# A change to a kernel

A Trainium2 kernel in raw Bass. Each change is traced through the code before it is run; then its result is given, and at the end why.

## The inputs

From the reference program:

~~~python
D_MODEL = 1024
BATCH = 1
SEQ = 256
DEPTH = 1
CONV_DIM = D_MODEL
CONV_KERNEL = 31
SSM_EXPAND = 2
SSM_DIM = SSM_EXPAND * D_MODEL
SSM_HEAD_DIM = 64
SSM_HEADS = SSM_DIM // SSM_HEAD_DIM
SSM_GROUPS = 4
SSM_STATE = 128
SSM_CONV = 4
SSM_CHUNK = 128
SSM_BC = 2 * SSM_GROUPS * SSM_STATE
FFN_DIM = 2816
FFN_CONV = 3
DN_ALPHA = (2 * DEPTH) ** 0.25
DN_BETA = (8 * DEPTH) ** -0.25
LN_EPS = 1e-5
RMS_EPS = 1e-5
IN_SIZES = (2 * CONV_DIM, SSM_DIM, SSM_DIM + SSM_BC, SSM_HEADS, D_MODEL, D_MODEL)
IN_DIM = sum(IN_SIZES)
MOBA_HEADS = 8
MOBA_HEAD_DIM = 64
MOBA_BLOCK = 256
MOBA_TOPK = 3
MOBA_Q_CHUNK = 64
DIFF_HEADS = 4
DIFF_HEAD_DIM = 64
ATTN_Q_BLOCK = 128
ROPE_THETA = 10000.0
N_GROUPS = 4
EXPERTS_PER_GROUP = 8
N_EXPERTS = N_GROUPS * EXPERTS_PER_GROUP
EXPERT_TOPK = 2
D_EXPERT = 512
NORM_EPS = 1e-6
NEG_INF = -1e30
MOBA_WIDTH = MOBA_HEADS * MOBA_HEAD_DIM
DIFF_QK_WIDTH = DIFF_HEADS * 2 * DIFF_HEAD_DIM
DIFF_V_WIDTH = DIFF_HEADS * 2 * DIFF_HEAD_DIM
def setup_inputs(seed=0):
    out = dict(first_inputs(seed))
    for name, value in second_inputs(seed + 1).items():
        if name != "x":
            out[name + "_2"] = value
    return out
def setup_inputs(seed=0):
    import zlib
    import numpy as np
    out = dict(_drawn_inputs(seed))
    spreads = {}
    factors = {'conv_dw_b': 6.866,
     'conv_ln_g': 5.606,
     'conv_ln_b': 8.0,
     'ssm_conv_b': 8.0,
     'ssm_d': 8.0,
     'ssm_norm_w': 3.841,
     'ffn_dw_b': 6.535,
     'b_ada_2': 2.769,
     'norm1_g_2': 8.0,
     'lambda_q1_2': 6.506,
     'lambda_k1_2': 5.391,
     'lambda_k2_2': 5.193,
     'diff_subln_g_2': 8.0,
     'norm2_g_2': 4.307,
     'b_group_2': 6.414,
     'b_expert_2': 8.0,
     'final_g_2': 2.947}
    for name, (base, spread) in spreads.items():
        noise = np.random.default_rng([zlib.crc32(name.encode()), seed]).standard_normal(out[name].shape)
        drawn = base * np.exp(spread * noise) if base else spread * noise
        out[name] = jnp.asarray(drawn.astype(out[name].dtype))
    for name, factor in factors.items():
        out[name] = (out[name] * factor).astype(out[name].dtype)
    return out
~~~

## The kernel

This version passes the check below. Parts that the changes do not touch are left out, as marked.

~~~python
from contextlib import ExitStack
import concourse.bass as bass
from concourse import mybir
P = 128
F32 = mybir.dt.float32
I32 = mybir.dt.int32
ALU = mybir.AluOpType
ACT = mybir.ActivationFunctionType
AX_X = mybir.AxisListType.X
ds = bass.ds
T = 256
TT = T // P
D = 1024
KD = D // P
CK = 31
SSM = 2048
KS = SSM // P
H = 32
HD = SSM // H
# ... lines 20 to 22 left out
FF = 2816
KF = FF // P
QK = 512
E_ = 32
EG = 4
EP = E_ // EG
DE = 512
CAP = 64
ALPHA = 2.0 ** 0.25
LN_EPS = 1e-5
# ... lines 33 to 36 left out
NB = 4
C_GLU, C_Z, C_XBC, C_DT, C_GA = 0, 2048, 4096, 7168, 7200
PARAMS = [("ln_in_g", 8), ("ln_in_b", 8), ("conv_w", 8 * CK), ("conv_b", 8), ("conv_ln_g", 8), ("conv_ln_b", 8),
          ("ssm_w", KX * 4), ("ssm_b", KX), ("ssm_d", KS), ("ssm_norm", KS), ("ln1_g", 8), ("ln1_b", 8),
          ("ffn_w", 2 * KF * 3), ("ffn_b", 2 * KF), ("ln2_g", 8), ("ln2_b", 8), ("b_ada", 48),
          ("norm1_g", 8), ("norm2_g", 8), ("subln_g", 1),
# ... lines 43 to 49 stand in the diff
        out[name] = (at, n)
        at += n
# ... lines 52 to 66 left out
TILE = tile_order()
# ... lines 68 to 76 left out
def program(nc, x, params, consts, final_rows, c_rows, w_in, w_conv_out, w_ssm_out, w_o, w_up, w_down, w_ada, w_in2, w_pm, w_pd, w_out2,
            w_route, w_gate_e, w_up_e, w_down_e, out):
    with ExitStack() as ctx:
        def sb(name, n, dt=F32):
            return ctx.enter_context(nc.sbuf_tensor(name, [P, n], dt))
        def sem(name):
            return ctx.enter_context(nc.semaphore(name))
        def v3(ap, b):
            return ap.rearrange("p (a b) -> p a b", b=b)
        par_t, con_t = sb("par", NPAR), sb("con", NCON)
        def par(name, a=0, n=None):
            o, w = PAR[name]
            return par_t[:, o + a:o + a + (w - a if n is None else n)]
        def con(name):
            o, w = CON[name]
            return con_t[:, o:o + w]
        def par_at(name, j):
            return par_t[:, ds(j + PAR[name][0], 1)]
        ident, upper, before, ones, swap_m = (con(n) for n in ("ident", "upper", "before", "ones", "swap"))
# ... lines 96 to 102 left out
        hT_t, resid_t, sc1_t, sc2_t = sb("hT", KD * T), sb("resid", KD * T), sb("scratch1", KD * T), sb("scratch2", KD * T)
        hT, resid, scr1, scr2 = v3(hT_t[:], T), v3(resid_t[:], T), v3(sc1_t[:], T), v3(sc2_t[:], T)
# ... lines 105 to 107 left out
        at = [0]
# ... lines 109 to 119 left out
        x_tok, conv_o, glu_v, xbcT, zs, gates, yz = (v3(x_tok, D), v3(conv_t, T), v3(glu_v, T + CK - 1), v3(xbc_t, T),
                                                     v3(z_t, T), v3(ga_t, T), v3(yz_t, T))
        at[0] = 0
# ... lines 123 to 129 stand in the diff
        ssm_sq = v3(region[:, 0:KS * T], T)
        c_act = arena[:, 3 * SLOT:3 * SLOT + D]
        half_t = v3(sc1_t[:, 0:1024], 512)
        sig_t = v3(sc2_t[:, 0:512], T)
        act_t = v3(region[:], T)
        at[0] = 0
        qk = v3(carve(region, 4 * 4 * T), T)
        vm = v3(carve(region, TT * QK), QK)
        at[0] = 4 * SLOT
# ... lines 139 to 149 left out
        at[0] = 0
# ... lines 151 to 160 left out
        at[0] = 0
# ... lines 162 to 167 left out
        at[0] = 0
        dtr, dtx, dte, dta, dts, eal = (carve(small, n) for n in (64, 64, 64, 64, 64, 32))
        mod = carve(small, 48)
        lam = carve(small, 4)
# ... lines 172 to 178 stand in the diff
        rt = sb("rt", 640)
        wexp, rank = sb("wexp", TT * E_), sb("rank", TT * E_)
        at[0] = 0
        def rcarve(n, w=None):
            r = carve(rt, n)
# ... lines 184 to 189 stand in the diff
        r_ghot, r_exp, r_prod = rcarve(TT * EG, EG), rcarve(TT * EG), rcarve(TT * E_)
        r_el, r_el2, r_hot1, r_hot2, r_wx = (rcarve(TT * EP, EP) for _ in range(5))
        r_top, r_tmp, r_m1, r_m2, r_e2, r_gs, r_w1, r_w2 = (rcarve(TT) for _ in range(8))
        cnt_f, cnt_i = sb("cnt_f", 1), sb("cnt_i", 1, I32)
        bank = [ctx.enter_context(nc.psum_tensor(f"bank{b}", [P, 512], F32)) for b in range(8)]
        sems = {}
        def sem_(name):
            if name not in sems:
                sems[name] = sem(name)
            return sems[name]
# ... lines 200 to 203 left out
        up_in, down_in = ([sem(f"{n}_in{e}") for e in range(2)] for n in ("up", "down"))
        tile_done = sem("tile_done")
# ... lines 206 to 211 left out
            def do(self, ins):
                ins.then_inc(self.sm, 1)
                self.n = self.n + 1
                self.eng.wait_ge(self.sm, self.n)
# ... lines 216 to 225 left out
        def wait_read(eng, n, turn=0):
            eng.wait_ge(tile_read[n % NB], n // NB + 2 + turn)
        def wait_all_read(eng, name):
            for n in {n % NB: n for n in tiles_of(name)}.values():
                wait_read(eng, n)
        def wait_tile(eng, name, t, turn=0):
            eng.wait_ge(tile_done, TILE[name, t] + 1 + NB * turn)
            return bank[TILE[name, t] % NB]
        def norm_count(p):
            return ("cn", "n1", "n2", "r1", "r2").index(p) + 1
        def read_sem(name, t):
            return tile_read[TILE[name, t] % NB]
# ... lines 238 to 260 left out
        def _(sp):
# ... lines 262 to 268 left out
                    return (tile_done, TILE[name, u // 2] + 1) if u % 2 else (sem_("down_unit"), u // 2 + 1)
# ... lines 270 to 322 left out
            def load_expert(slot, arrival, w, e, pair):
                src = w[:, ds(pair * 2 + e, 1), :].rearrange("p e n -> p (e n)")
# ... lines 325 to 373 left out
            for c in range(TT):
                for half in range(2):
                    sp.wait_ge(sem_("out_ready"), 2 * c + half + 1)
                    sp.dma_start(out[c * P:(c + 1) * P, half * 512:(half + 1) * 512],
                                 out_t[:, c, half * 512:(half + 1) * 512]).then_inc(out_written, 16)
            sp.wait_ge(out_written, 64)
# ... lines 380 to 387 stand in the diff
                    pool.wait_ge(sem_("state_done"), g - 1)
                nc.gpsimd.tensor_tensor(
                    xds[:, g % 2, :].rearrange("p (h d) -> p h d", h=8),
                    xdt[:, 0, g * 512:(g + 1) * 512].rearrange("p (h d) -> p h d", h=8),
# ... lines 392 to 405 stand in the diff
                nc.gpsimd.tensor_tensor(yz[:, 2 * t:2 * t + 2, :], yz[:, 2 * t:2 * t + 2, :], zs[:, 2 * t:2 * t + 2, :],
                                        ALU.mult).then_inc(sem_("yz_ready"), 1)
            def ffn_product(t, turn=0):
                pool.wait_ge(sem_("silu_gate"), t + 1 + 4 * turn)
# ... lines 410 to 417 left out
            for c in range(TT):
                pool.wait_ge(sem_("part_ready"), c + 1)
                nc.gpsimd.tensor_tensor(hrest[:, c, :], hrest[:, c, :], hpart[0][:, c, :],
                                        ALU.subtract).then_inc(sem_("rest_ready"), 1)
            for c in range(TT):
                pool.wait_ge(sem_("part_ready"), TT + c + 1)
                nc.gpsimd.tensor_tensor(hpart[2][:, c, :], hrest[:, c, :], hpart[1][:, c, :],
                                        ALU.subtract).then_inc(sem_("rest_ready"), 1)
        @block.tensor
        def _(pe):
            mm, tr = nc.tensor.matmul, nc.tensor.transpose
            def open_tile(name, t, turn=0):
                n = TILE[name, t]
                pe.wait_ge(tile_read[n % NB], n // NB + 1 + turn)
                return bank[n % NB]
            def have(name, u, turn=0):
# ... lines 434 to 452 stand in the diff
                    tile(name, 2 * u + j, turn, KD, lambda k, m: w[:, k, m, j * P:(j + 1) * P], src,
                         None if j else ready)
            def stage(name, units, unit, src):
# ... lines 456 to 476 stand in the diff
            for c in range(TT):
                pe.wait_ge(sem_("xn_ready"), c + 1)
                for t in range(4):
                    b = v3((bank[TILE["h", t] % NB] if c else open_tile("h", t))[:], T)
# ... lines 481 to 483 left out
                    if c:
                        last.then_inc(tile_done, 1)
# ... lines 486 to 497 left out
            with pe.Fori(0, 2) as i:
                for u in (2, 3):
                    unit_512("xbc", u, hT, i)
            pe.wait_ge(sem_("a_ready"), 1)
# ... lines 502 to 509 stand in the diff
                for j in range(4):
                    if t < 8:
                        src = xbcT[:, (t % 4) * 4 + j, (t // 4) * P:(t // 4 + 1) * P]
                    else:
# ... lines 514 to 527 stand in the diff
                if hf == 0:
                    if g:
                        pe.wait_ge(sem_("mt_ready"), 2 * rnd)
# ... lines 531 to 537 left out
                    if g:
# ... lines 539 to 546 stand in the diff
                    n = 2 * rnd + c
                    pe.wait_ge(sem_("mt_ready"), n + 1)
                    if c == 1:
                        pe.wait_ge(sem_("ce_ready"), rnd + 1)
                        pe.wait_ge(sem_("state_ready"), g + 1)
                    for j in range(4):
                        h, o = g * 8 + hf * 4 + j, (j % 2) * HD
                        dst = b[o:o + HD, j // 2, c * P:(c + 1) * P]
                        last = mm(dst, xdt[:, c, h * HD:(h + 1) * HD], ein[:, n % 2, j * P:(j + 1) * P],
                                  start=True, stop=c == 0)
                        if c == 1:
                            last = mm(dst, state[:, g % 2, (hf * 4 + j) * HD:(hf * 4 + j + 1) * HD],
                                      cexp[:, hf, j * P:(j + 1) * P], start=False, stop=True)
# ... lines 560 to 583 stand in the diff
                for u in range(2, 4):
                    unit_halves("up", u, hT, i)
            unit_halves("up", 10, hT)
            for t in range(4):
# ... lines 588 to 600 stand in the diff
                b = open_tile("swap", t)
                wait_read(pe, TILE["qk", t])
                mm(b[:], swap_m, raw[t], start=True, stop=True).then_inc(tile_done, 1)
            for t in range(4):
                swap(t)
            for u in range(2):
                w = v3(have("v", u)[:], 512)
                for c in range(TT):
# ... lines 609 to 611 left out
                    last.then_inc(tile_done, 1)
# ... lines 613 to 653 left out
            for a in range(16):
# ... lines 655 to 659 left out
                def some(k0, k1):
# ... lines 661 to 663 left out
                    if m and k1 == KD:
                        last.then_inc(tile_done, 1)
# ... lines 666 to 671 left out
            for name, src, ready, n in (("proj_m", om, "o_read", 8), ("proj_d", od, "on_ready", 4)):
                pe.wait_ge(sem_(ready), n)
                w = v3(have(name, 0)[:], D)
                for t in range(4):
# ... lines 676 to 682 stand in the diff
                mm(bank[4 + half][:, 0:512], ones, g2_diag[:, half * 512:(half + 1) * 512], start=True,
# ... lines 684 to 753 left out
            def down(v):
# ... lines 755 to 762 left out
            def spread(r, v):
                pe.wait_ge(sem_("oute_ready"), v * 2 + 4)
                pe.wait_ge(sem_("selT_ready"), v + 1)
                for q in range(4):
                    c, half = q // 2, q % 2
# ... lines 768 to 794 left out
        def _(act):
            f = nc.scalar.activation
# ... lines 797 to 803 stand in the diff
                        f(scr2[:, 2 * q:2 * q + 2, :], src[:, 2 * q:2 * q + 2, :], ACT.Square).then_inc(sem_(p + "_sq"), 1)
                act.wait_ge(sem_("norm_var"), norm_count(p))
                f(stat[:, T:2 * T], stat[:, 0:T], ACT.Sqrt).then_inc(sem_("norm_std"), 1)
                if p == "r1":
# ... lines 808 to 817 stand in the diff
            act.wait_ge(params_in, 16)
            for t in (0, 2):
                b = wait_tile(act, "h", t)
                for m in range(2):
# ... lines 822 to 826 left out
                    else:
                        ins.then_inc(read_sem("h", t), 1)
            wait_all_read(act, "h")
            f(resid_t[:], hT_t[:], ACT.Copy, scale=ALPHA).then_inc(sem_("resid_ready"), 1)
# ... lines 831 to 838 left out
            with act.Fori(0, 3) as i:
                for t in range(4):
                    wait_read(act, TILE["xbc", t], i)
# ... lines 842 to 848 left out
                            ins.then_inc(sem_("xbc_ready"), 1)
# ... lines 850 to 855 stand in the diff
                    wait_read(act, TILE["glu", t - 4])
                f(stat[:, (t % 4) * T:(t % 4 + 1) * T], b[:, T:2 * T], ACT.Tanh, scale=0.5).then_inc(sem_("tanh_ready"), 1)
            def read_whole(name, t):
                b = wait_tile(act, name, t)
                dst, func, scale = (z_t, ACT.Silu, 1.0) if name == "z" else (ga_t, ACT.Tanh, 0.5)
                f(dst[:, t * 512:(t + 1) * 512], b[:], func, scale=scale).then_inc(read_sem(name, t), 1)
# ... lines 862 to 864 left out
            f(btok, b[:], ACT.Copy).then_inc(read_sem("xtok", 8), 1)
            for rnd, (name, u) in enumerate(ROUNDS):
                g, hf = rnd // 2, rnd % 2
# ... lines 868 to 870 left out
                        act.wait_ge(tile_done, TILE["ssd", rnd - 3] + 1)
                    f(state[:, g % 2, :], bank[7][:], ACT.Copy).then_inc(sem_("state_ready"), 1)
                for c in range(TT):
                    n = 2 * rnd + c
                    if c == 1:
                        act.wait_ge(sem_("seg_done"), n + 1)
                        if g:
                            act.wait_ge(tile_done, TILE["ssd", rnd - 2] + 1)
                        f(cexp[:, hf, :], bank[5][:], ACT.Exp).then_inc(sem_("cexp_done"), 1)
                    act.wait_ge(sem_("seg_masked"), n + 1)
# ... lines 881 to 886 left out
            for g in range(G):
                act.wait_ge(tile_done, TILE["ssd", 7] + 1)
                act.wait_ge(sem_("yz_ready"), 2 * g + 2)
                f(ssm_sq[:, 4 * g:4 * g + 4, :], yz[:, 4 * g:4 * g + 4, :], ACT.Square).then_inc(sem_("ysq_ready"), 1)
            for t in range(4, 6):
                read_whole("gate", t)
            act.wait_ge(sem_("yvar_ready"), 2)
# ... lines 894 to 901 stand in the diff
            f(c_act, c_act, ACT.Silu).then_inc(sem_("c_ready"), 1)
            def silu_gate(t, turn=0):
                act.wait_ge(sem_("ffn_conv"), t + 1 + 4 * turn)
                if t >= 2:
                    act.wait_ge(sem_("act_ready"), t - 1 + 4 * turn)
                f(sig_t[:, t % 2, :], half_t[:, t % 2, 0:T], ACT.Silu).then_inc(sem_("silu_gate"), 1)
            for t in range(4):
                silu_gate(t)
            with act.Fori(0, 4) as i:
                for t in range(4, 8):
# ... lines 912 to 918 stand in the diff
                b = wait_tile(act, "qk", t)
                f(raw[t], b[:], ACT.Copy).then_inc(read_sem("qk", t), 1)
            for t in range(4):
                b = wait_tile(act, "v", t)
                f((vm if t < 2 else vd)[:, t % 2, :], b[:], ACT.Copy).then_inc(read_sem("v", t), 1)
# ... lines 924 to 929 left out
            def move(a):
# ... lines 931 to 938 left out
                dst = om[:, a // 2, :] if a < 8 else od[:, n - 8, :]
# ... lines 940 to 961 left out
            act.wait_ge(sem_("norm_ssq"), norm_count("r2"))
            def read_h(c):
                dst = hrest[:, c, :].rearrange("p (m i) -> p m i", m=KD)
# ... lines 965 to 1020 left out
            f(oute[:, 0, :], r_tok[:, 0, :], ACT.Square, accum_out=ssum[:, 0:1]).then_inc(sem_("out_sq"), 1)
# ... lines 1022 to 1024 left out
        def _(dve):
            V = nc.vector
            own = Own(dve, dve_step)
            do = own.do
            stt, ts, tt = V.scalar_tensor_tensor, V.tensor_scalar, V.tensor_tensor
            def bc(ap, n):
                return ap.unsqueeze(1).to_broadcast([P, n, T])
# ... lines 1032 to 1053 stand in the diff
                dve.wait_ge(x_in[c], 16)
                for half in range(2):
                    do(V.bn_stats(x_part[:, 12 * c + 6 * half:12 * c + 6 * half + 6],
                                  x_tok[:, c, half * 512:(half + 1) * 512]))
# ... lines 1058 to 1084 left out
            with dve.Fori(0, 3) as i:
                own.turns(i, 28, 3)
                for t in range(4):
                    b = wait_tile(dve, "xbc", t, i)
                    for m in range(2):
                        j = i * 8 + (2 * t + m)
                        src = b[:, m * T:(m + 1) * T].unsqueeze(1)
                        do(ts(xbcT[:, ds(j, 1), :], src, par_at("ssm_w", j * 4 + 3), None, ALU.mult))
                        for s in range(1, 4):
                            ins = stt(xbcT[:, ds(j, 1), s:T], src[:, :, 0:T - s], par_at("ssm_w", j * 4 + (3 - s)),
                                      xbcT[:, ds(j, 1), s:T], ALU.mult, ALU.add)
                            if m == 1 and s == 3:
                                ins.then_inc(read_sem("xbc", t), 1)
                            else:
                                do(ins)
# ... lines 1100 to 1105 stand in the diff
                dve.wait_ge(sem_("tanh_ready"), t + 1)
                stt(glu_v[:, t, CK - 1:], stat[:, (t % 4) * T:(t % 4 + 1) * T], 1.0, b[:, 0:T], ALU.add,
                    ALU.mult).then_inc(read_sem("glu", t), 1)
            for t in range(4):
                glu(t)
            for t in range(8):
                b = wait_tile(dve, "xtok", t)
                c, q = t // 4, t % 4
                tt(xdt[:, c, q * 512:(q + 1) * 512].rearrange("p (h d) -> p h d", h=8),
                   b[:].rearrange("p (h d) -> p h d", h=8),
                   dtr[:, c * H + q * 8:c * H + (q + 1) * 8].unsqueeze(2).to_broadcast([P, 8, HD]),
                   ALU.mult).then_inc(read_sem("xtok", t), 1)
# ... lines 1118 to 1122 left out
                       ALU.add).then_inc(sem_("tap"), 1)
            def taps(a, b):
                with dve.Fori(a, b) as i:
                    for k in range(KD):
                        dve.wait_ge(sem_("tap"), i * KD + (k - KD + 1))
                        stt(conv_o[:, k, :], glu_v[:, k, ds(i, T)], par_at("conv_w", i + k * CK), conv_o[:, k, :],
                            ALU.mult, ALU.add).then_inc(sem_("tap"), 1)
            def mask_step(rnd, c):
                n, g, hf = 2 * rnd + c, rnd // 2, rnd % 2
                dve.wait_ge(sem_("seg_done"), n + 1)
# ... lines 1133 to 1135 left out
                    dve.wait_ge(*((tile_done, TILE["ssd", rnd - 1] + 1) if c else (sem_("y_half"), rnd)))
# ... lines 1137 to 1141 left out
                        ins.then_inc(sem_("seg_masked"), 1)
                    else:
                        do(ins)
            def decay_step(rnd, c):
                n, g, hf = 2 * rnd + c, rnd // 2, rnd % 2
# ... lines 1147 to 1155 left out
            def skip(t):
                b = wait_tile(dve, "ssd", t)
                for m in range(2):
# ... lines 1159 to 1162 left out
                    else:
                        ins.then_inc(read_sem("ssd", t), 1)
            for rnd, (name, u) in enumerate(ROUNDS):
# ... lines 1166 to 1169 left out
                if name == "glu":
                    glu(2 * u)
                    glu(2 * u + 1)
                elif rnd == 2:
                    first_tap()
                    taps(1, 3)
# ... lines 1176 to 1182 stand in the diff
                   ALU.add).then_inc(sem_("yvar_ready"), 1)
            dve.wait_ge(sem_("ystd_ready"), 1)
            do(V.reciprocal(stat[:], stat[:]))
            dve.wait_ge(sem_("ysq_ready"), 4)
            dve.wait_ge(sem_("yz_ready"), 8)
            for j in range(KS):
                g = j // 4
                stt(yz[:, j, :], yz[:, j, :], par("ssm_norm", j, 1), stat[:, g * T:(g + 1) * T], ALU.mult,
                    ALU.mult).then_inc(sem_("yn_ready"), 1)
            taps(22, CK)
            def open_gate(name, t, first):
# ... lines 1194 to 1205 stand in the diff
                wait_read(dve, TILE["conv_out", t])
                wait_read(dve, TILE["ssm_out", t])
# ... lines 1208 to 1218 stand in the diff
                if t >= 2:
                    dve.wait_ge(sem_("act_ready"), t - 1 + 4 * turn)
                for step in range(3):
                    for m in range(2):
                        ch = turn * 4 + (t + m * KF)
                        src, dst = b[:, m * T:(m + 1) * T], half_t[:, t % 2, m * T:(m + 1) * T]
# ... lines 1225 to 1231 left out
                dve.sem_inc(read_sem("up", t), 1)
                dve.sem_inc(sem_("ffn_conv"), 1)
            def ada_sum(i, turn=0):
                dve.wait_ge(sem_(f"ada_in{i % 2}"), turn * 16 + (i // 2 + 1) * 16)
                w = v3(expert[4 + i % 2], D)
# ... lines 1237 to 1243 stand in the diff
                ffn_conv(t)
                if t % 2:
# ... lines 1246 to 1253 left out
            for t in (20, 21):
                ffn_conv(t)
# ... lines 1256 to 1268 stand in the diff
            dve.wait_ge(sem_("ada_summed"), 48)
            do(tt(mod, mod, par("b_ada"), ALU.add))
            dve.sem_inc(sem_("mod_ready"), 1)
# ... lines 1272 to 1274 left out
            do(ts(par("subln_g"), par("subln_g"), 1.0 - LAM_INIT, None, ALU.mult))
            for q, (a, b) in enumerate((("lam_q1", "lam_k1"), ("lam_q2", "lam_k2"))):
# ... lines 1277 to 1283 stand in the diff
                if a >= 2:
                    dve.wait_ge(sem_("exped"), 2 * (a - 1))
                stt(srow[:, r, :], bank[4 + r][:], 0.125, con("att_mask"), ALU.mult, ALU.add).then_inc(sem_("masked"), 1)
# ... lines 1287 to 1309 left out
            cos, sin = bc(con("cos"), 2), bc(con("sin"), 2)
            for t in range(8):
                b = wait_tile(dve, "swap", t)
                dst = qk[:, 2 * t:2 * t + 2, :]
# ... lines 1314 to 1374 left out
            def first_of_max(src, n, hot, top, tmp):
                place = con("place")[:, 0:n].unsqueeze(1).to_broadcast([P, TT, n])
# ... lines 1377 to 1432 left out
            def add_spread(v):
                for q in range(4):
                    dve.wait_ge(sem_("spread_done"), v * 4 + (q + 1))
                    dve.wait_ge(sem_("y_added"), v * 4 + (q + 1))
                    part = r_tok[:, q // 2, (q % 2) * 512:(q % 2 + 1) * 512]
# ... lines 1438 to 1498 left out
def kernel(**inputs):
# ... lines 1500 to 1506 left out
    def taps(w):
        return np.reshape(w.T, (-1, P, w.shape[0])).transpose(1, 0, 2).reshape(P, -1)
# ... lines 1509 to 1533 left out
    tables = {
        "ident": np.eye(P, dtype=f32), "upper": (i[:, None] <= i[None, :]).astype(f32),
        "before": (i[:, None] < i[None, :]).astype(f32), "ones": np.ones((P, P), f32), "swap": swap,
        "ssm_mask": np.where(i[None, :] >= i[:, None], f32(0), f32(NEG)), "att_mask": att,
# ... lines 1538 to 1543 stand in the diff
              "c_rows": np.ascontiguousarray(every(a["c_2"])), "x": a["x"][0]}
# ... lines 1545 to 1557 left out
~~~

## The check

Each version is built for the chip and then run in the instruction-level simulator with its race detector on. The run must end, and the outputs must be finite and agree with the reference within bounds. A version can fail by a data race, a semaphore race, a deadlock, NaN or inf, wrong values, a read of memory that it has not written, or a refusal by the build. The simulator fills memory that was never written with NaN and refuses most reads of bytes that still belong to an earlier tile. The race detector takes semaphore waits and drains, with what follows from them, as order. Queue order serves between TensorE's matmuls and transposes, except in the row-tile case below; on another engine it does not order a compute instruction's write after an earlier compute instruction's read, whatever the distance. It also counts as data races, when nothing orders them, two engines on one PSUM bank and 32-partition quadrant, reads included; two matmuls from different row tiles of one tiling mode into one bank and quadrant; and two Pool instructions in which different Q7 cores both read or both write the same 16 partitions, the cores being counted from each operand's start partition. A wait on an engine's compute instruction covers its earlier compute instructions. Most reads of SBUF or PSUM bytes last written under another tensor's name are refused, padding included.

## Change 1, to the kernel above

~~~diff
--- before.py
+++ after.py
@@ -43,7 +43,7 @@
           ("dt_bias", H), ("a_log", H), ("b_route", EG + E_), ("lam_q1", 64), ("lam_q2", 64), ("lam_k1", 64),
           ("lam_k2", 64)]
 CONSTS = [("ident", P), ("upper", P), ("before", P), ("ones", P), ("swap", P), ("ssm_mask", P), ("att_mask", 2 * T),
-          ("cos", T), ("sin", T), ("slot", CAP), ("place", EP)]
+          ("cos", T), ("sin", T), ("slot", CAP), ("place", EP), ("seg_pick", 16)]
 def offsets(table):
     at, out = 0, {}
     for name, n in table:
@@ -123,7 +123,7 @@
         xdt = v3(carve(region, TT * SSM), SSM)
         btok = carve(region, G * P)
         xds = v3(carve(region, 2 * 8 * HD), 8 * HD)
-        abc = v3(sc1_t[:, 0:1024], 512)
+        seg_rows = v3(sc1_t[:, 0:512], T)
         ein = v3(sc1_t[:, 1024:2048], 512)
         cexp = v3(sc2_t[:, 0:1024], 512)
         state = v3(sc2_t[:, 1024:2048], 512)
@@ -172,7 +172,7 @@
         dstate = carve(small, 32)
         assert at[0] <= 448
         gs1, gs2, g1h = sb("gs1", 8), sb("gs2", 8), sb("g1h", 8)
-        acs = sb("acs", 64)
+        acs, acs_twice = sb("acs", 64), sb("acs_twice", 128)
         lamp = sb("lamp", 128)
         mx, ssum, rsum = sb("mx", 4), sb("ssum", 4), sb("rsum", 4)
         lg = sb("lg", TT * (EG + E_))
@@ -184,6 +184,7 @@
             return r if w is None else v3(r, w)
         x_part, x_stat = rt[:, 0:12 * TT], rt[:, 12 * TT:14 * TT]
         dt_rows = rt[:, 14 * TT:14 * TT + T]
+        acs_rows = rt[:, 512:640]
         logit_rows = stat[:, 2 * T:3 * T]
         mask_t = rcarve(TT * E_)
         mask = v3(mask_t, E_)
@@ -380,8 +381,8 @@
         @block.gpsimd
         def _(pool):
             nc.gpsimd.memset(glu_v[:, :, 0:CK - 1], 0.0).then_inc(sem_("padded"), 1)
-            n = 0
             pool.wait_ge(sem_("decay_ready"), 1)
+            pool.wait_ge(sem_("acs_rows"), 1)
             for g in range(G):
                 wait_read(pool, TILE["xtok", g])
                 if g >= 2:
@@ -392,14 +393,13 @@
                     dstate[:, g * 8:(g + 1) * 8].unsqueeze(2).to_broadcast([P, 8, HD]), ALU.mult
                 ).then_inc(sem_("xds_ready"), 1)
                 for hf in range(2):
-                    for c in range(TT):
-                        if n >= 2:
-                            pool.wait_ge(sem_("seg_done"), n - 1)
-                        h0 = c * H + g * 8 + hf * 4
-                        nc.gpsimd.tensor_copy(abc[:, n % 2, :].rearrange("p (h t) -> p h t", h=4),
-                                              dta[:, h0:h0 + 4].unsqueeze(2).to_broadcast([P, 4, P])
-                                              ).then_inc(sem_("abc_ready"), 1)
-                        n += 1
+                    rnd = g * 2 + hf
+                    if rnd >= 2:
+                        pool.wait_ge(sem_("seg_done"), 2 * rnd - 2)
+                    nc.gpsimd.tensor_tensor(v3(seg_rows[:, rnd % 2, :], P),
+                                            acs_rows.unsqueeze(1).to_broadcast([P, 2, P]),
+                                            con("seg_pick")[:, 2 * rnd:2 * rnd + 2].unsqueeze(2).to_broadcast([P, 2, P]),
+                                            ALU.mult).then_inc(sem_("seg_rows"), 1)
             for t in range(8):
                 wait_read(pool, TILE["ssd", t])
                 wait_read(pool, TILE["z", t])
@@ -434,19 +434,24 @@
                 n = U0(name) + u
                 pe.wait_ge(dense_in[n % 2], arrived(n) + turn * (32 if name in HALVES else 16))
                 return dense[n % 2]
-            def tile(name, t, turn, k_n, chunk, src, ready=None):
+            def tile(name, t, turn, k_n, chunk, src, ready=None, between=None, half=None):
                 b = v3(open_tile(name, t, turn)[:], T)
                 for m in range(2):
                     for k in range(k_n):
                         if ready is not None and m == 0:
                             ready(k)
-                        last = mm(b[:, m, :], chunk(k, m), src[:, k, :], start=k == 0, stop=k == k_n - 1)
+                        dst = bank[6][:, 0:T] if m and half is not None else b[:, m, :]
+                        last = mm(dst, chunk(k, m), src[:, k, :], start=k == 0, stop=k == k_n - 1)
+                    if m == 0 and half is not None:
+                        last.then_inc(half, 1)
+                    if m == 0 and between is not None:
+                        between()
                 last.then_inc(tile_done, 1)
-            def unit_512(name, u, src, turn=0, ready=None):
+            def unit_512(name, u, src, turn=0, ready=None, half=None):
                 w = v3(have(name, u, turn)[:], 512)
                 for j in range(2):
                     tile(name, 2 * u + j, turn, KD, lambda k, m: w[:, k, (2 * j + m) * P:(2 * j + m + 1) * P], src,
-                         None if j else ready)
+                         None if j else ready, half=half if j else None)
             def unit_halves(name, u, src, turn=0, ready=None):
                 w = have(name, u, turn)[:].rearrange("p (k h n) -> p k h n", k=KD, h=2)
                 for j in range(2):
@@ -456,21 +461,19 @@
                 with pe.Fori(0, units // 2) as i:
                     for u in range(2):
                         unit(name, u, src, i)
-            def norm(p, src, ready, centre=True, filler=lambda: None):
+            def norm(p, src, centre=True):
                 if centre:
-                    for k in range(KD):
-                        if k % 2 == 0:
-                            ready(k // 2)
-                        last = mm(bank[7][:, 0:T], ones, src[:, k, :], start=k == 0, stop=k == KD - 1)
-                    last.then_inc(sem_(p + "_sum"), 1)
-                filler()
+                    for i, part in enumerate((scr2[:, 0, :], src[:, 6, :], src[:, 7, :])):
+                        pe.wait_ge(sem_(p + "_part"), i + 1)
+                        last = mm(bank[7][:, 0:T], ones, part, start=i == 0, stop=i == 2)
+                    last.then_inc(sem_("norm_sum"), 1)
                 for k in range(KD):
-                    if k % 2 == 0:
-                        pe.wait_ge(sem_(p + "_sq"), k // 2 + 1)
+                    if p == "r1" and k < 2:
+                        pe.wait_ge(sem_("r1_first"), 1)
+                    elif k % 2 == 0:
+                        pe.wait_ge(sem_(p + "_sq"), k // 2 + (0 if p == "r1" else 1))
                     last = mm(bank[7][:, 0:T], ones, scr2[:, k, :], start=k == 0, stop=k == KD - 1)
                 last.then_inc(sem_("norm_ssq"), 1)
-            def after_tile(name):
-                return lambda q: wait_read(pe, TILE[name, q])
             def by_chunk(name):
                 return lambda k: pe.wait_ge(sem_(name), k + 1)
             pe.wait_ge(consts_in, 16)
@@ -502,8 +505,10 @@
             for c in range(TT):
                 mm(bank[6][:, c * H:(c + 1) * H], upper, dta[:, c * H:(c + 1) * H], start=True, stop=True)
             mm(bank[6][:, 2 * H:3 * H], ones, dta[:, 0:H], start=True, stop=True).then_inc(sem_("acs_done"), 1)
-            for u in range(2):
-                unit_halves("glu", u, hT)
+            unit_halves("glu", 0, hT)
+            pe.wait_ge(sem_("decay_diff"), 1)
+            tr(bank[6][:, P:2 * P], acs_twice[:], ident).then_inc(sem_("acs_turned"), 1)
+            unit_halves("glu", 1, hT)
             pe.wait_ge(sem_("xbc_ready"), 12)
             for t in range(9):
                 b = open_tile("xtok", t)
@@ -514,14 +519,16 @@
                         src = xbcT[:, KS + j, 0:P]
                     last = tr(b[:, j * P:(j + 1) * P], src, ident)
                 last.then_inc(tile_done, 1)
-            def seg(n):
-                pe.wait_ge(sem_("abc_ready"), n + 1)
-                if n >= 2:
-                    pe.wait_ge(sem_("seg_masked"), n - 1)
-                for j in range(4):
-                    last = mm(bank[4 + n % 2][:, j * P:(j + 1) * P], abc[:, n % 2, j * P:(j + 1) * P], upper,
-                              start=True, stop=True)
-                last.then_inc(sem_("seg_done"), 1)
+            def seg(rnd):
+                pe.wait_ge(sem_("seg_rows"), rnd + 1)
+                if rnd:
+                    pe.wait_ge(sem_("seg_masked"), 2 * rnd)
+                for d in range(2):
+                    for c in range(TT):
+                        q = slice((2 * c + d) * 32, (2 * c + d + 1) * 32)
+                        last = mm(bank[4 + c][:, d * T:(d + 1) * T], ones[q, :], seg_rows[q, rnd % 2, :], start=True, stop=True)
+                        if d:
+                            last.then_inc(sem_("seg_done"), 1)
             order = [(g, hf, c) for g in range(G) for hf in range(2) for c in range(TT)]
             for rnd, (name, u) in enumerate(ROUNDS):
                 g, hf = rnd // 2, rnd % 2
@@ -539,8 +546,7 @@
                         pe.wait_ge(sem_("state_ready"), g)
                     mm(bank[7][:, 0:512], btok[:, g * P:(g + 1) * P], xds[:, g % 2, :], start=True,
                        stop=True).then_inc(sem_("state_done"), 1)
-                seg(2 * rnd)
-                seg(2 * rnd + 1)
+                seg(rnd)
                 (unit_halves if name == "glu" else unit_512)(name, u, hT)
                 b = v3(open_tile("ssd", rnd)[:], T)
                 for c in range(TT):
@@ -560,24 +566,28 @@
                     last.then_inc(tile_done if c else sem_("y_half"), 1)
             unit_512("gate", 2, hT)
             for g in range(G):
-                pe.wait_ge(sem_("ysq_ready"), g + 1)
-                for k in range(4):
-                    last = mm(bank[4 + g // 2][:, (g % 2) * T:(g % 2 + 1) * T], ones, ssm_sq[:, 4 * g + k, :],
-                              start=k == 0, stop=k == 3)
+                pe.wait_ge(sem_("ysq_added"), g // 2 + 1)
+                last = mm(bank[4 + g // 2][:, (g % 2) * T:(g % 2 + 1) * T], ones, ssm_sq[:, 4 * g, :],
+                          start=True, stop=True)
             last.then_inc(sem_("yssq_done"), 1)
             unit_512("gate", 3, hT)
-            def ssm_out(u):
+            def ssm_out(u, between=None):
                 w = v3(have("ssm_out", u)[:], 256)
                 tile("ssm_out", u, 0, KS, lambda k, m: w[:, k, m * P:(m + 1) * P], yz,
-                     None if u else by_chunk("yn_ready"))
+                     None if u else by_chunk("yn_ready"), between)
             for u in range(3):
                 ssm_out(u)
-            norm("cn", conv_o, lambda q: pe.wait_ge(sem_("tap"), CK * KD), filler=lambda: ssm_out(3))
+            pe.wait_ge(sem_("cn_part"), 1)
+            mm(bank[7][:, 0:T], ones, scr2[:, 0, :], start=True, stop=True).then_inc(sem_("norm_sum"), 1)
+            def cn_squares():
+                pe.wait_ge(sem_("cn_part"), 2)
+                mm(bank[7][:, 0:T], ones, scr2[:, 0, :], start=True, stop=True).then_inc(sem_("norm_ssq"), 1)
+            ssm_out(3, cn_squares)
             unit_512("conv_out", 0, conv_o, ready=by_chunk("cn_out"))
             unit_512("conv_out", 1, conv_o)
             unit_512("mix", 0, gates, ready=lambda k: pe.wait_ge(sem_("merged"), k // 2 + 1))
-            unit_512("mix", 1, gates)
-            norm("n1", resid, after_tile("mix"))
+            unit_512("mix", 1, gates, half=sem_("mix_half"))
+            norm("n1", resid)
             unit_halves("up", 0, hT, ready=by_chunk("n1_out"))
             unit_halves("up", 1, hT)
             with pe.Fori(0, 4) as i:
@@ -588,13 +598,14 @@
                 b = v3(open_tile("down", t)[:], T)
                 for m in range(2):
                     w = v3(have("down", 2 * t + m)[:, 0:KF * P], P)
+                    dst = bank[6][:, 0:T] if (t, m) == (3, 1) else b[:, m, :]
                     for k in range(KF):
                         if t == 0 and m == 0:
                             pe.wait_ge(sem_("act_ready"), k + 1)
-                        last = mm(b[:, m, :], w[:, k, :], act_t[:, k, :], start=k == 0, stop=k == KF - 1)
+                        last = mm(dst, w[:, k, :], act_t[:, k, :], start=k == 0, stop=k == KF - 1)
                     last.then_inc(tile_done if m else sem_("down_unit"), 1)
-            norm("n2", resid, after_tile("down"))
-            norm("r1", resid, None, centre=False)
+            norm("n2", resid)
+            norm("r1", resid, centre=False)
             for u in range(4):
                 unit_512("qk", u, hT, ready=None if u else by_chunk("r1_out"))
             def swap(t):
@@ -676,7 +687,7 @@
                     tile(name, t, 0, 4, lambda k, m: w[:, k, (2 * t + m) * P:(2 * t + m + 1) * P], src)
             unit_512("out2", 0, gates2, ready=lambda k: pe.wait_ge(sem_("merged2"), k // 2 + 1))
             unit_512("out2", 1, gates2)
-            norm("r2", resid, None, centre=False)
+            norm("r2", resid, centre=False)
             pe.wait_ge(sem_("g2_diag"), KD)
             pe.wait_ge(sem_("ovar_ready"), 2)
             for half in range(2):
@@ -797,7 +808,7 @@
             own = Own(act, act_step)
             act.dma_start(con_t[:], consts).then_inc(consts_in, 16)
             act.dma_start(v3(wdt[:], H), rows(w_in)[:, :, C_DT:C_DT + H]).then_inc(wdt_in, 16)
-            def norm(p, src, ready, b=None, func=ACT.Identity, dst=None):
+            def norm(p, src, ready, b=None, func=ACT.Identity, dst=None, after=None):
                 if ready is not None:
                     for q in range(4):
                         ready(q)
@@ -808,10 +819,12 @@
                     act.wait_ge(sem_("mod_ready"), 1)
                 if b is not None:
                     for k in range(KD):
-                        act.wait_ge(sem_(p + "_scaled"), k + 1)
+                        act.wait_ge(sem_("norm_scaled"), KD * norm_count(p) - KD + k + 1)
                         f(dst[:, k, :], dst[:, k, :], func, bias=b(k)).then_inc(sem_(p + "_out"), 1)
-            def by(name, step=1):
-                return lambda q: act.wait_ge(sem_(name), step * (q + 1))
+                        if after is not None:
+                            after(k)
+            def by(name, step=1, after=0):
+                return lambda q: act.wait_ge(sem_(name), after + step * (q + 1))
             for c in range(TT):
                 act.wait_ge(sem_("x_var"), c + 1)
                 f(rsum[:, c:c + 1], x_stat[:, 2 * c + 1:2 * c + 2], ACT.Sqrt).then_inc(sem_("x_std"), 1)
@@ -850,6 +863,8 @@
             own.end()
             act.wait_ge(sem_("decay_diff"), 1)
             f(dstate, dstate, ACT.Exp).then_inc(sem_("decay_ready"), 1)
+            act.wait_ge(sem_("acs_turned"), 1)
+            f(acs_rows, bank[6][:, P:2 * P], ACT.Copy).then_inc(sem_("acs_rows"), 1)
             def glu_tanh(t):
                 b = wait_tile(act, "glu", t)
                 if t >= 4:
@@ -894,8 +909,8 @@
             f(stat[:], stat[:], ACT.Sqrt).then_inc(sem_("ystd_ready"), 1)
             for t in range(6, 8):
                 read_whole("gate", t)
-            norm("cn", scr1, by("cn_centred"), b=lambda k: par("conv_ln_b", k, 1), func=ACT.Silu, dst=conv_o)
-            norm("n1", scr1, by("n1_centred"), b=lambda k: par("ln1_b", k, 1), dst=hT)
+            norm("cn", scr1, by("norm_centred", after=4 * norm_count("cn") - 4), b=lambda k: par("conv_ln_b", k, 1), func=ACT.Silu, dst=conv_o)
+            norm("n1", scr1, by("norm_centred", after=4 * norm_count("n1") - 4), b=lambda k: par("ln1_b", k, 1), dst=hT)
             act.wait_ge(sem_("n1_out"), KD)
             f(resid_t[:], hT_t[:], ACT.Copy, scale=ALPHA).then_inc(sem_("resid_ready"), 1)
             act.wait_ge(sem_("c_in"), 16)
@@ -912,7 +927,11 @@
                     silu_gate(t, i)
             for t in (20, 21):
                 silu_gate(t)
-            norm("n2", scr1, by("n2_centred"), b=lambda k: par("ln2_b", k, 1), dst=resid)
+            def first_square(k):
+                if k == 3:
+                    act.wait_ge(sem_("n2_out"), 2)
+                    f(scr2[:, 0:2, :], resid[:, 0:2, :], ACT.Square).then_inc(sem_("r1_first"), 1)
+            norm("n2", scr1, by("norm_centred", after=4 * norm_count("n2") - 4), b=lambda k: par("ln2_b", k, 1), dst=resid, after=first_square)
             norm("r1", resid, None, b=lambda k: mod[:, k:k + 1], dst=hT)
             act.wait_ge(sem_("norm_ssq"), norm_count("r1"))
             for t in range(8):
@@ -1032,22 +1051,22 @@
             def norm(p, src, dst, g, eps, centre=True, filler=lambda: None):
                 x_ = src
                 if centre:
-                    dve.wait_ge(sem_(p + "_sum"), 1)
+                    dve.wait_ge(sem_("norm_sum"), norm_count(p))
                     do(ts(stat[:, 0:T], bank[7][:, 0:T], 1.0 / D, None, ALU.mult))
                     for q in range(4):
                         tt(scr1[:, 2 * q:2 * q + 2, :], src[:, 2 * q:2 * q + 2, :], bc(stat[:, 0:T], 2),
-                           ALU.subtract).then_inc(sem_(p + "_centred"), 1)
+                           ALU.subtract).then_inc(sem_("norm_centred"), 1)
                     x_ = scr1
                 filler()
                 dve.wait_ge(sem_("norm_ssq"), norm_count(p))
                 if centre:
-                    dve.wait_ge(sem_(p + "_centred"), 4)
+                    dve.wait_ge(sem_("norm_centred"), 4 * norm_count(p))
                 ts(stat[:, 0:T], bank[7][:, 0:T], 1.0 / D, eps, ALU.mult, ALU.add).then_inc(sem_("norm_var"), 1)
                 dve.wait_ge(sem_("norm_std"), norm_count(p))
                 do(V.reciprocal(stat[:, T:2 * T], stat[:, T:2 * T]))
                 for k in range(KD):
                     stt(dst[:, k, :], x_[:, k, :], g(k), stat[:, T:2 * T], ALU.mult,
-                        ALU.mult).then_inc(sem_(p + "_scaled"), 1)
+                        ALU.mult).then_inc(sem_("norm_scaled"), 1)
             for b in range(NB):
                 dve.sem_inc(tile_read[b], 1)
             for c in range(TT):
@@ -1100,6 +1119,8 @@
             own.end()
             dve.wait_ge(sem_("acs_done"), 1)
             do(V.tensor_copy(acs[:], bank[6][:, 0:2 * H]))
+            do(V.tensor_copy(acs_twice[:].rearrange("p (c d h) -> p c d h", c=TT, d=2),
+                             v3(acs[:], H).unsqueeze(2).to_broadcast([P, TT, 2, H])))
             tt(dstate, bank[6][:, 2 * H:3 * H], acs[:, 0:H], ALU.subtract).then_inc(sem_("decay_diff"), 1)
             def glu(t):
                 b = wait_tile(dve, "glu", t)
@@ -1176,7 +1197,13 @@
                 else:
                     taps(3 * (rnd - 2), 3 * (rnd - 1))
                 skip(rnd)
-            taps(18, 22)
+            taps(18, 20)
+            for half in range(2):
+                dve.wait_ge(sem_("ysq_ready"), 2 * half + 2)
+                sq = ssm_sq[:, 8 * half:8 * half + 8, :].rearrange("p (g k) t -> p g k t", g=2)
+                do(tt(sq[:, :, 0:2, :], sq[:, :, 0:2, :], sq[:, :, 2:4, :], ALU.add))
+                tt(sq[:, :, 0, :], sq[:, :, 0, :], sq[:, :, 1, :], ALU.add).then_inc(sem_("ysq_added"), 1)
+            taps(20, 22)
             dve.wait_ge(sem_("yssq_done"), 1)
             for q in range(2):
                 ts(stat[:, q * 512:(q + 1) * 512], bank[4 + q][:], 1.0 / 512, RMS_EPS, ALU.mult,
@@ -1194,12 +1221,25 @@
                 b = wait_tile(dve, name, t)
                 part = gates[:, first + 2 * t:first + 2 * t + 2, :]
                 stt(part, part, 1.0, v3(b[:], T), ALU.add, ALU.mult).then_inc(read_sem(name, t), 1)
+            def add_chunks(src, p):
+                do(tt(scr2[:, 0:4, :], src[:, 0:4, :], src[:, 4:8, :], ALU.add))
+                do(tt(scr2[:, 0:2, :], scr2[:, 0:2, :], scr2[:, 2:4, :], ALU.add))
+                tt(scr2[:, 0, :], scr2[:, 0, :], scr2[:, 1, :], ALU.add).then_inc(sem_(p), 1)
+            def add_six(p):
+                do(tt(scr2[:, 0:2, :], resid[:, 0:2, :], resid[:, 2:4, :], ALU.add))
+                do(tt(scr2[:, 0:2, :], scr2[:, 0:2, :], resid[:, 4:6, :], ALU.add))
+                tt(scr2[:, 0, :], scr2[:, 0, :], scr2[:, 1, :], ALU.add).then_inc(sem_(p), 1)
+            dve.wait_ge(sem_("tap"), CK * KD)
+            dve.wait_ge(tile_done, TILE["ssd", 7] + 1)
+            add_chunks(conv_o, "cn_part")
             wait_all_read(dve, "gate")
             for t in range(3):
                 open_gate("ssm_out", t, 8)
-            dve.wait_ge(sem_("tap"), CK * KD)
             dve.wait_ge(sem_("yn_ready"), KS)
-            norm("cn", conv_o, conv_o, lambda k: par("conv_ln_g", k, 1), LN_EPS)
+            def cn_squares():
+                dve.wait_ge(sem_("cn_sq"), 4)
+                add_chunks(scr2, "cn_part")
+            norm("cn", conv_o, conv_o, lambda k: par("conv_ln_g", k, 1), LN_EPS, filler=cn_squares)
             open_gate("ssm_out", 3, 8)
             for t in range(4):
                 open_gate("conv_out", t, 0)
@@ -1208,11 +1248,19 @@
                 tt(gates[:, 2 * t:2 * t + 2, :], gates[:, 2 * t:2 * t + 2, :], gates[:, 8 + 2 * t:10 + 2 * t, :],
                    ALU.add).then_inc(sem_("merged"), 1)
             dve.wait_ge(sem_("resid_ready"), 1)
-            for t in range(4):
+            for t in range(3):
                 b = wait_tile(dve, "mix", t)
                 stt(resid[:, 2 * t:2 * t + 2, :], v3(b[:], T), 0.5, resid[:, 2 * t:2 * t + 2, :], ALU.mult,
                     ALU.add).then_inc(read_sem("mix", t), 1)
-            wait_all_read(dve, "mix")
+                wait_read(dve, TILE["mix", t])
+            add_six("n1_part")
+            dve.wait_ge(sem_("mix_half"), 1)
+            b = bank[TILE["mix", 3] % NB]
+            stt(resid[:, 6, :], b[:, 0:T], 0.5, resid[:, 6, :], ALU.mult, ALU.add).then_inc(sem_("n1_part"), 1)
+            wait_tile(dve, "mix", 3)
+            stt(resid[:, 7, :], bank[6][:, 0:T], 0.5, resid[:, 7, :], ALU.mult, ALU.add).then_inc(sem_("n1_part"), 1)
+            dve.wait_ge(sem_("n1_part"), 3)
+            dve.sem_inc(read_sem("mix", 3), 1)
             norm("n1", resid, hT, lambda k: par("ln1_g", k, 1), LN_EPS)
             def ffn_conv(t, turn=0):
                 b = wait_tile(dve, "up", t, turn)
@@ -1237,7 +1285,7 @@
                 for m in range(4):
                     stt(w[:, m, :], w[:, m, :], 1.0, c_act, ALU.mult, ALU.mult,
                         accum_out=mod[:, ds(turn * 8 + (4 * i + m), 1)]).then_inc(sem_("ada_summed"), 1)
-            dve.wait_ge(sem_("n1_scaled"), KD)
+            dve.wait_ge(sem_("norm_scaled"), KD * norm_count("n1"))
             dve.wait_ge(sem_("n1_out"), KD)
             dve.wait_ge(sem_("c_ready"), 1)
             for t in range(4):
@@ -1256,13 +1304,21 @@
             ada_sum(10)
             ada_sum(11)
             dve.wait_ge(sem_("resid_ready"), 2)
-            for t in range(4):
+            for t in range(3):
                 b = wait_tile(dve, "down", t)
                 tt(resid[:, 2 * t:2 * t + 2, :], v3(b[:], T), resid[:, 2 * t:2 * t + 2, :],
                    ALU.add).then_inc(read_sem("down", t), 1)
-            wait_all_read(dve, "down")
+                wait_read(dve, TILE["down", t])
+            add_six("n2_part")
+            dve.wait_ge(sem_("down_unit"), 4)
+            b = bank[TILE["down", 3] % NB]
+            tt(resid[:, 6, :], b[:, 0:T], resid[:, 6, :], ALU.add).then_inc(sem_("n2_part"), 1)
+            wait_tile(dve, "down", 3)
+            tt(resid[:, 7, :], bank[6][:, 0:T], resid[:, 7, :], ALU.add).then_inc(sem_("n2_part"), 1)
+            dve.wait_ge(sem_("n2_part"), 3)
+            dve.sem_inc(read_sem("down", 3), 1)
             norm("n2", resid, resid, lambda k: par("ln2_g", k, 1), LN_EPS)
-            for q in range(4):
+            for q in range(1, 4):
                 dve.wait_ge(sem_("n2_out"), 2 * q + 2)
                 part = resid[:, 2 * q:2 * q + 2, :]
                 tt(scr2[:, 2 * q:2 * q + 2, :], part, part, ALU.mult).then_inc(sem_("r1_sq"), 1)
@@ -1277,7 +1333,7 @@
                 do(tt(lamp[:, q * 64:(q + 1) * 64], par(a), par(b), ALU.mult))
                 V.tensor_reduce(lam[:, q:q + 1], lamp[:, q * 64:(q + 1) * 64], AX_X, ALU.add).then_inc(sem_("lam_sums"), 1)
             norm("r1", resid, hT, lambda k: gs1[:, k:k + 1], NORM_EPS, centre=False)
-            dve.wait_ge(sem_("r1_scaled"), KD)
+            dve.wait_ge(sem_("norm_scaled"), KD * norm_count("r1"))
             def maxima(a):
                 r = a % 2
                 dve.wait_ge(sem_("scored"), a + 1)
@@ -1538,6 +1594,8 @@
         "cos": np.cos(ang).astype(f32), "sin": np.sin(ang).astype(f32),
         "slot": np.broadcast_to(np.arange(CAP, dtype=f32), (P, CAP)),
         "place": np.broadcast_to(np.arange(EP, dtype=f32), (P, EP)),
+        "seg_pick": ((i % H)[:, None] == (np.arange(16) // 2 * 4 + np.arange(16) % 2)[None, :] + 2 * (i // H % 2)[:, None]
+                     ).astype(f32),
     }
     consts = np.ascontiguousarray(np.concatenate([tables[n] for n, _ in CONSTS], axis=1).astype(f32))
     arrays = {"params": params, "consts": consts, "final_g": np.ascontiguousarray(every(a["final_g_2"])),
~~~

### Trace

1. The hunks, in order.
 - CONSTS and `tables` gain `seg_pick` [P,16].
 - `abc` becomes `seg_rows`, sc1 columns 0:512 as [P,2,256]. New `acs_twice` [P,128]; `acs_rows` = rt columns 512:640.
 - Pool: a new wait on `acs_rows`; one multiply per round replaces two broadcast copies.
 - PE `tile`, `unit_512`: `between` and `half`, bank 6 for a second half. PE `norm`: sums from `_part` buffers, new `r1_first`.
 - PE: transpose into bank 6 columns 128:256; `seg(rnd)` with 32-row operands into banks 4 and 5; `ysq_added`; `cn_part`; mix and down halves.
 - ACT: `norm_scaled`/`norm_centred` counts, the `acs_rows` copy, `first_square`.
 - DVE: shared norm semaphores, `acs_twice`, ssm_sq folding, `add_chunks`, `add_six`, split last tiles of mix and down.

2. `seg_pick`: column 2*rnd+j selects `i % H == 4*rnd + j + 2*(i//H % 2)`. For rnd 0, column 0 selects partitions 0, 34, 64, 98. `acs_twice` is laid out (c d h), so after the transpose partition 64c+32d+h holds chunk c, head h. Block q = 2c+d therefore holds heads 4rnd+2d+j, j = 0,1. A 32-row product with ones broadcasts exactly one row per j into columns d*256+j*128. The four heads land in order in the bank, so the values are right.

3. Are the bytes of `acs_twice` and `acs_rows` ready? DVE `do` waits for `acs`, then for `acs_twice`, then `tt(dstate...)` increments `decay_diff`. PE waits `decay_diff` 1 before `tr(bank[6][:, P:2 * P], ...)`, so DVE's bank 6 reads are over too. ACT waits `acs_turned` before its copy; Pool waits `acs_rows` 1. ACT runs the copy before `glu_tanh`, and PE needs only glu unit 0 before `tr`, whose two tiles do not wait for glu to be read within themselves. No cycle shows here.

4. Pool rewriting `seg_rows`: round rnd waits `seg_done` at 2*rnd-2. PE gives two increments a round, so rounds 0 to rnd-2 are done: rnd 2 waits 2, rnd 7 waits 12. The slot is rnd % 2, so the write after read is covered.

5. `seg(rnd)` order by hand, rnd 0. The loop is d outer, c inner:
 - d=0,c=0: `q` = 0:32, bank 4, columns 0:256, no increment.
 - d=0,c=1: `q` = 64:96, bank 5, columns 0:256, no increment.
 - d=1,c=0: `q` = 32:64, bank 4, columns 256:512, `seg_done` 1.
 - d=1,c=1: `q` = 96:128, bank 5, columns 256:512, `seg_done` 2.
 Starts 0, 32, 64, 96 are legal row positions, and all four outputs span partitions 0:128, that is all four quadrants.

6. Does something order the first against the third? Both write bank 4, quadrants 0 to 3, from row tiles 0 and 32 of the same 32-row mode. Between them stands only the matmul into bank 5. The only PE waits are `seg_rows` and `seg_masked`, both ahead of the loop, and the d=0 matmuls carry no increment to wait on. The columns differ, but the Trainium skill's PSUM page guards by bank and quadrant, not address, and reports the collision between different row tiles as measured. Its TensorE page says tiles in different row groups run concurrently with starts about 4 ns apart. Queue order does not serve across row tiles of one tiling mode in one bank and quadrant under the check. The same holds for bank 5 with row tiles 64 and 96. This is a PSUM race on every round, beginning with round 0.

7. Could the old readers save it? `if rnd: pe.wait_ge(sem_("seg_masked"), 2 * rnd)` orders round rnd against the masks of round rnd-1, not the two halves inside one round. It does not reach the pair. The finding stands.

8. The ssm norm. DVE waits `ysq_ready` 2 then 4, folds chunks in place with `do` between the steps, and PE waits `ysq_added` g//2+1, reading chunk 4g. Group sums are chunks 0+2 and 1+3, then their sum: right. ACT's squares need `ssd` 7 and `yz_ready`, and DVE has finished `skip(7)` first, so DVE holds nothing back here.

9. The cn norm. `add_chunks` writes scr2 0:4 after `tile_done` for ssd 7, which closes the reads of `cexp` and `state`. PE reads chunk 0 and gives `norm_sum` 1; DVE centres after that; ACT squares after `norm_centred`. `cn_squares` waits `cn_sq` 4 and gives `cn_part` 2. Ordered.

10. Shared counts. cn, n1, n2 have `norm_count` 1, 2, 3: `norm_centred` reaches 4, 8, 12 and ACT waits 1..4, 5..8, 9..12. `norm_scaled` adds 8 per norm; r1 is count 4 and waits 25..32. `norm_sum` is 1, 2, 3. These come from one engine each and agree.

11. mix and down halves. For mix tile 3, m=0 goes to its ring bank with `mix_half`, m=1 to bank 6, whose last earlier reader is DVE's `decay_step`, reached through PE's `mt_ready` waits. DVE reads the ring bank while PE writes bank 6: different banks. The ring bank is released by `dve.sem_inc(read_sem("mix", 3), 1)` after `n1_part` 3. Down is alike: `down_unit` reaches 4 at t=3, m=0. `add_six` for n2 overwrites `sig_t`, but down tile 0 required every `act_ready`, so Pool's reads are over.

12. r1: PE waits `r1_first` for chunks 0 and 1, then `r1_sq` 1, 2, 3 for k = 2, 4, 6; DVE gives three increments for q = 1..3. ACT's `first_square` waits its own `n2_out` 2. Counts agree.

13. Weighing. Values, counts and bank 6 close. The one fault is in `seg`: row tiles 0 and 32 into bank 4, and 64 and 96 into bank 5, with no wait between. It is present on every schedule and occurs in the first round, well before anything later could go wrong. Nothing printed suggests a build refusal. The forecast is a data race reported on the PSUM bank.

Verdict before the run: it fails with a data race (chance of passing: 9 in 100).

### Result

The version failed with a data race.

~~~text
PsumBankConflict: PSUM bank conflict (core 0): PE WRITE(bank4) and the earlier PE WRITE(bank4) both use PSUM bank 4, partitions 0-31, and nothing orders them: the earlier instruction is PE instruction #326 and engine PE is only synchronized with PE instructions through #322. PSUM collision: two Tensor Engine matmuls from different row tiles (stationary operands at SBUF partitions 0 and 32, tiling mode 32x128) write the same PSUM bank quadrant (partitions 0-127 and 0-127) without ordering. The PE array runs different row tiles of one tiling mode concurrently; on trn2 this is NRT error 1004 (PSUM_COLLISION) at 4 or more fp32 columns per matmul and silently wrong sums at 1-2 columns.
Prior Instruction I-1128 :  PE Matmult wait:S[seg_rows]>=1 out=[dt.float32@bank4_set:[[512, 128], [1, 256]]] in=[dt.float32@scratch1_set:[[2048, 32], [1, 256]], dt.float32@con_set+384:[[1880, 32], [1, 128]]] start_tensor_calc=True stop_tensor_calc=True tile_size=(32, 128) tile_position=(0, 0) 
Current Instruction I-1130 :  PE Matmult out=[dt.float32@bank4_set+256:[[512, 128], [1, 256]]] in=[dt.float32@scratch1_set+65536:[[2048, 32], [1, 256]], dt.float32@con_set+60544:[[1880, 32], [1, 128]]] start_tensor_calc=True stop_tensor_calc=True tile_size=(32, 128) tile_position=(32, 0)  update:S[seg_done]++1
~~~

## Trying a fix

Steps 5 and 6 found this fault: PE #326, out at `bank4_set`, `tile_position=(0, 0)`, and I-1130, out at `bank4_set+256`, `tile_position=(32, 0)`, have no wait between them. A completion wait between the two `d` passes must cover both banks.

~~~diff
--- before.py
+++ after.py
@@ -525,4 +525,7 @@
                     pe.wait_ge(sem_("seg_masked"), 2 * rnd)
                 for d in range(2):
+                    if d:
+                        last.then_inc(sem_("acs_turned"), 1)
+                        pe.wait_ge(sem_("acs_turned"), rnd + 2)
                     for c in range(TT):
                         q = slice((2 * c + d) * 32, (2 * c + d + 1) * 32)
~~~

The increment on the `d=0`, bank 5 matmul covers the bank 4 matmul before it, so both second-row-tile writes start after completion. `acs_turned` reaches 1 at the transpose and rnd + 2 in each round. ACT's wait for 1 precedes `acs_rows`, Pool's `seg_rows` and thus every added increment, so reuse brings no semaphore race and needs no new semaphore. The remaining risk is a second fault hidden in the norm or bank 6 changes; the counts traced there agree, so passing is likelier. Chance of passing: 80 in 100.

The patched version passed the check.

The pass confirms that a completion wait between the two `d` passes orders both pairs for the check and that reusing `acs_turned` raises no semaphore race. The bank 5 pair was not tested alone, and the patched version was not run on a chip. The patch cures the fault. It gives up the overlap between the two passes: the second bank 4 write also waits for the bank 5 matmul, which it does not need.

## Why change 1 failed

The deciding rule is in the message and in the Trainium skill's PSUM page: different row tiles of one tiling mode may not write one bank and quadrant at the same time, and queue order does not prevent it. Before the change each matmul in `seg(n)` read all 128 rows of `abc` and `upper`, so all four shared one row tile and queue order served. A chip would be harmed: the page reports wrong sums or an error, and each matmul here writes 256 columns.

The trace in hindsight. Steps 5 and 6 decided it, by listing the four matmuls with their rows and banks. Step 7 rightly ruled out `seg_masked`, which covers only earlier rounds.

Step 11 rests partly on left-out lines: "whose last earlier reader is DVE's `decay_step`" for bank 6, and Pool's reads of `sig_t`.

The `ysq_added`, `cn_part`, `norm_scaled` and bank 6 half-tile lines of steps 8 to 12 stand unaltered in the patched version, so its pass settles those doubts for the simulator. The `seg_pick` table of step 2 stands unaltered too, and its values passed.

To carry over. When a matmul is split into operands at different SBUF row starts, list each one's row tile with its output bank and quadrants; two row tiles of one tiling mode that share a bank and quadrant need a completion wait or an explicit drain between them, even for disjoint columns and on one queue.
